# A change to a kernel

A Trainium2 kernel in Tile. Each change is traced through the code before it is run; then its result is given, and at the end why.

## The inputs

From the reference program:

~~~python
D_MODEL = 2048
BATCH = 1
SEQ = 256
DEPTH = 2
PLE_DIM = 256
D_FF = 4 * D_MODEL
EPS = 1e-6
NEG = -1e30
FORCE_BONUS = 1e6
LRU_WIDTH = D_MODEL // 2
LRU_HEADS = 16
LRU_HEAD_DIM = LRU_WIDTH // LRU_HEADS
CONV_WIDTH = 4
LRU_C = 8.0
POOL_WIDTH = D_MODEL // 2
POOL_WINDOWS = (2, 4, 8, 16)
POOL_GROUPS = len(POOL_WINDOWS)
POOL_GROUP_DIM = POOL_WIDTH // POOL_GROUPS
AB_IN = 2 * LRU_WIDTH + POOL_WIDTH
AB_MIX = LRU_WIDTH + POOL_WIDTH
N_HEADS = 16
HEAD_DIM = D_MODEL // N_HEADS
N_KV = 4
HPG = N_HEADS // N_KV
KV_WIDTH = N_KV * HEAD_DIM
CMP_LEN = 32
CMP_STRIDE = 16
CMP_HIDDEN = 512
SEL_LEN = 64
SEL_TOPN = 16
WINDOW = 512
N_BRANCH = 3
Q_BLOCK = 32
C_MIX = N_HEADS * HEAD_DIM
C_IN = C_MIX + 6 * KV_WIDTH + N_BRANCH * N_HEADS
N_EVEN = (DEPTH + 1) // 2
N_ODD = DEPTH // 2
kernel_name = 'hybrid_rglru_pool_nsa'
~~~

The reference program's inputs, by name, type and shape:

~~~text
x: float32 [1, 256, 2048]
p: float32 [2, 1, 256, 256]
ln_mix_g: float32 [2, 2048]
ab_w_in: float32 [1, 2048, 3072]
ab_conv_w: float32 [1, 4, 1024]
ab_conv_b: float32 [1, 1024]
ab_w_rgate: float32 [1, 16, 64, 64]
ab_b_rgate: float32 [1, 1024]
ab_w_igate: float32 [1, 16, 64, 64]
ab_b_igate: float32 [1, 1024]
ab_lambda: float32 [1, 1024]
ab_pool_w: float32 [1, 4, 256, 256]
ab_pool_scale: float32 [1, 1024]
ab_w_out: float32 [1, 2048, 2048]
c_w_in: float32 [1, 2048, 5168]
c_cmp_pos_k: float32 [1, 32, 128]
c_cmp_w1_k: float32 [1, 32, 128, 512]
c_cmp_w2_k: float32 [1, 512, 128]
c_cmp_pos_v: float32 [1, 32, 128]
c_cmp_w1_v: float32 [1, 32, 128, 512]
c_cmp_w2_v: float32 [1, 512, 128]
c_w_out: float32 [1, 2048, 2048]
ln_mlp_g: float32 [2, 2048]
mlp_w_up: float32 [2, 2048, 8192]
mlp_w_down: float32 [2, 8192, 2048]
ln_ple_g: float32 [2, 2048]
ple_w_gate: float32 [2, 2048, 2048]
ple_w_proj: float32 [2, 256, 2048]
ln_final_g: float32 [2048]
~~~

## The kernel

This version passes the check below. Parts that the changes do not touch are left out, as marked.

~~~python
from contextlib import ExitStack
import numpy as np
import concourse.bass as bass
import concourse.tile as tile
from concourse import mybir
from concourse._compat import with_exitstack
F32 = mybir.dt.float32
F32R = mybir.dt.float32r
AF = mybir.ActivationFunctionType
OP = mybir.AluOpType
P = 128
T = 256
D = 2048
KD = D // P
FF = 8192
NH = 16
NKV = 4
HD = 128
NC = 15
EPS = 1e-6
MASK = 1.0e33
LOWEST = -3.0e38
GELU_C = 0.7978845608028654
GELU_S = 0.044715 ** 0.5
QSCALE = HD ** -0.5
SLOPES = [2.0 ** (-0.5 * (h + 1)) for h in range(NH)]
WINDOWS = (2, 4, 8, 16)
KCAT = 528
G_MIX, G_MLP, G_PLE = 0, 32, 64
V_CONV, V_CONVB, V_BR, V_BI, V_LAM, V_POOL = 0, 32, 40, 48, 56, 64
def host_consts():
    ident = np.eye(P, dtype=np.float32)
    p = np.arange(P)[:, None]
    dmat = np.full((P, 272 + KCAT), MASK, np.float64)
    def put(at, i, keys):
        d = (i * P + p) - keys[None, :]
        dmat[:, at:at + len(keys)] = np.where(d >= 0, d, MASK)
# ... lines 38 to 47 left out
    t = np.arange(T)
    inv = np.stack([1.0 / np.minimum(t[:16] + 1, w) for w in WINDOWS])
    inv = np.broadcast_to(inv[None], (P, 4, 16))
    rowok = (np.arange(P) >= 31).astype(np.float32)[:, None]
    f = lambda a: np.ascontiguousarray(a, dtype=np.float32)
    return {"ident": ident, "dmat": f(dmat), "invc": f(inv), "rowok": f(rowok)}
def host_layout(i):
    col = lambda v: np.asarray(v).reshape(-1, P).T
    feat = lambda v: np.asarray(v).T.reshape(-1, P, T).transpose(1, 0, 2)
    c = np.ascontiguousarray
    def tiles(w):
        w = np.asarray(w)
        n = min(4, w.shape[0] // P)
        return w.reshape(-1, n, P, w.shape[1] // 512, 512).transpose(3, 0, 2, 1, 4)
    def blocks(w):
        w = np.asarray(w)
        return w.reshape(w.shape[0] // T, 2, P, 2, 2, 512).transpose(3, 0, 2, 1, 4, 5).reshape(
            2, w.shape[0] // T, P, 4, 512)
    put = {
        "x": c(np.asarray(i["x"][0]).reshape(2, P, D).transpose(1, 0, 2)),
        "xT": c(feat(i["x"][0])),
        "pT": c(np.stack([feat(v[0]) for v in i["p"]])),
        "gfin": c(np.asarray(i["ln_final_g"])[None]),
        "gains": c(np.concatenate([col(i[n]) for n in ("ln_mix_g", "ln_mlp_g", "ln_ple_g")], 1)),
# ... lines 72 to 80 left out
    for n in ("mlp_w_down", "ple_w_gate", "ple_w_proj"):
        put[n] = c(np.stack([blocks(w) for w in i[n]]))
    put["mlp_w_up"] = c(np.stack([np.stack([blocks(np.asarray(w)[:, q * D:(q + 1) * D]) for q in range(4)])
                                  for w in i["mlp_w_up"]]))
    for n in ("c_cmp_w1_k", "c_cmp_w1_v"):
# ... lines 86 to 88 left out
    put["ab_pool_w"] = c(np.asarray(i["ab_pool_w"][0]).reshape(4, 2, P, T).transpose(2, 0, 1, 3))
    for n in ("ab_w_rgate", "ab_w_igate"):
        put[n] = c(np.asarray(i[n][0]).reshape(8, 2, 64, 64).transpose(1, 2, 0, 3))
    return put
@with_exitstack
def trunk(ctx: ExitStack, tc: tile.TileContext, a: dict, out: bass.AP):
    nc = tc.nc
    pool = lambda name, bufs, **kw: ctx.enter_context(tc.tile_pool(name=name, bufs=bufs, **kw))
    cp = pool("cp", 1)
    bigp = pool("bigp", 6)
    rawp = pool("rawp", 3)
    hip = pool("hip", 4)
    lop = pool("lop", 4)
    sm = pool("sm", 2)
    psp = pool("psp", 8, space=bass.MemoryType.PSUM)
    ctx.enter_context(tc.manual_schedule())
    act, dve, pe = nc.scalar, nc.vector, nc.tensor
    def bank():
        return psp.tile([P, 512], F32, name="ps")
    def big(dt=F32R, shape=(P, 8, 512)):
        return bigp.tile(list(shape), dt, name="big")
    def utile():
        return sm.tile([P, 4, T], F32, name="u", bufs=1)
    def ttile():
        return sm.tile([P, T], F32, name="t", bufs=12)
    def bc(x, n):
        return x[:, None, :].to_broadcast([P, n, x.shape[-1]])
    gains = cp.tile([P, 96], F32, name="gains")
    h = cp.tile([P, 2, D], F32, name="h")
    ssq = cp.tile([P, 2, 4], F32, name="ssq")
    rs = cp.tile([P, 4, 2], F32, name="rs")
    jk = cp.tile([P, 512], F32, name="jk")
    vecs = cp.tile([P, 72], F32, name="vecs")
    posT = cp.tile([P, 64], F32, name="posT")
    rowok = cp.tile([P, 1], F32, name="rowok")
    ident = cp.tile([P, P], F32, name="ident")
    ones = cp.tile([P, P], F32, name="ones")
    epsb = cp.tile([P, 1], F32, name="epsb")
    acc = cp.tile([P, T], F32, name="acc")
    nc.gpsimd.memset(ones, 1.0)
    nc.gpsimd.memset(epsb, EPS)
    warm = cp.tile([P, 1], F32, name="warm")
    act.activation(warm, epsb, AF.Exp)
    nc.sync.dma_start(gains, a["gains"])
    xT = big(F32, (P, KD, T))
    def load_x(k0, k1):
        nc.sync.dma_start(xT[:, k0:k1, :], a["xT"][:, k0:k1, :])
# ... lines 136 to 139 left out
    LOOK, AHEAD, SUMS = 3, 3, 4
    def emit_dma(u):
        ld = loads[u]
        ld["raw"] = rawp.tile([P, 4, 512], F32, name="raw")
        nk, w = ld["nk"], ld["w"]
        if u >= 4:
            nc.sync.dma_start(ld["raw"][:, :nk, :w], ld["src"])
            return
        for k, n in ((0, 1), (1, 1), (2, 2)) if u == 0 else ((0, 2), (2, 2)):
            load_x(4 * u + k, 4 * u + k + n)
            nc.sync.dma_start(ld["raw"][:, k:k + n, :w], ld["src"][:, k:k + n, :])
    def dmas(upto):
        while state["dma"] < len(loads) and state["dma"] <= upto:
            emit_dma(state["dma"])
            state["dma"] += 1
    def emit_sum(s):
        if "add" in halves[s]:
            u = halves[s]["at"][0]
            dmas(u)
            halves[s]["src"] = halves[s]["add"](loads[u]["raw"])
    def emit_hi(s):
        u, k0, nk = halves[s]["at"]
        dmas(u + AHEAD - 1)
        w = loads[u]["w"]
        if "add" not in halves[s]:
            at = k0 if isinstance(k0, slice) else slice(k0, k0 + nk)
            halves[s]["src"] = loads[u]["raw"][:, at, :w]
        halves[s]["hi"] = hip.tile([P, 2, 512], F32R, name="hi")
        for k in (slice(0, 1), slice(1, nk)) if s == 0 else (slice(0, nk),):
            act.activation(halves[s]["hi"][:, k, :w], halves[s]["src"][:, k, :], AF.Copy)
    def emit_lo(s):
        lo = halves[s]["lo"] = lop.tile([P, 2, 512], F32R, name="lo")
        src = halves[s]["src"]
        nk, w = src.shape[1], src.shape[2]
        for k in (slice(0, 1), slice(1, nk)) if s == 0 else (slice(0, nk),):
            dve.tensor_tensor(lo[:, k, :w], src[:, k, :], halves[s]["hi"][:, k, :w].bitcast(F32), op=OP.subtract)
    def splits(which, upto):
        while state[which] < len(halves) and state[which] <= upto:
            {"sum": emit_sum, "hi": emit_hi, "lo": emit_lo}[which](state[which])
            state[which] += 1
    def add_load(src, fns):
        nk, w = src.shape[1], src.shape[2]
        u = len(loads)
        loads.append({"src": src, "nk": nk, "w": w})
        for n, fn in enumerate(fns):
            halves.append({"at": (u, 2 * n, min(2, nk - 2 * n))})
            steps.append(("w", len(halves) - 1, fn))
    def add_blocks(src, parts):
        u = len(loads)
        loads.append({"src": src, "nk": 4, "w": 512})
        for k0, nk, add, fn in parts:
            halves.append({"at": (u, k0, nk)} if add is None else {"at": (u, k0, nk), "add": add})
            steps.append(("w", len(halves) - 1, fn))
    def add_hook(fn):
        steps.append(("h", None, fn))
    def after(n, fn):
        later.setdefault(state["step"] + n, []).append(fn)
    def stages(n, fns, at=0, every=1.0):
        for j in range(n):
            for i, f in enumerate(fns):
                after(at + int(j * every) + i, lambda f=f, j=j: f(j))
    def run():
# ... lines 202 to 222 left out
    def linear(w, c0, groups, X, done, order=None, packed=()):
        nk = w.shape[3]
        K = w.shape[1] * nk
        order = order or range(K)
        j0 = 0
        for G in groups:
            box = {}
            def half(hi, lo, j0=j0, G=G, n0=0, box=box):
# ... lines 231 to 233 left out
                for kk in range(2):
                    x = X(order[n0 + kk])
                    first, last = n0 + kk == 0, n0 + kk == K - 1
                    for j in range(G):
                        cols = slice(j * P, (j + 1) * P)
                        if j0 in packed:
                            b = box["b"][j // 2][:, (j % 2) * T:(j % 2 + 1) * T]
                            mm = ((hi, 0), (hi, T), (lo, 0))
                            for n, (wt, x0) in enumerate(mm):
                                pe.matmul(b, lhsT=wt[:, kk, cols], rhs=x[:, x0:x0 + T], start=first and n == 0 and j % 2 == 0,
                                          stop=last and n == 2, skip_group_check=True)
# ... lines 245 to 258 left out
    class Sums:
        def __init__(self, banks):
            self.banks, self.packed, self.t = banks, banks.packed, {}
        def copy(self, j):
            if not self.packed:
                self.t[j] = ttile()
                act.activation(self.t[j], self.banks[j][:, T:], AF.Copy)
        def psum(self, j):
            return self.banks[j // 2][:, (j % 2) * T:(j % 2 + 1) * T]
        def add(self, j, dst=None):
            if self.packed:
                self.t[j] = ttile()
            dst = self.t[j] if dst is None else dst
            if self.packed:
                dve.tensor_copy(dst, self.psum(j))
            else:
                dve.tensor_tensor(dst, self.banks[j][:, :T], self.t[j], op=OP.add)
        def times(self, j, r, dst=None):
            if self.packed:
                self.t[j] = ttile()
                src = self.psum(j)
            else:
                self.add(j)
                src = self.t[j]
            dve.tensor_tensor(self.t[j] if dst is None else dst, src, r, op=OP.mult)
    def square(k):
        t = acc if k == 0 else ttile()
        act.activation(t, xT[:, k, :], AF.Square)
        return t
    def sum_up(k, t):
        if k:
            dve.tensor_tensor(acc, acc, t, op=OP.add)
    def rstd_first(st, key, at):
        std = ttile()
        def first():
            b = bank()
            pe.matmul(b[:, :T], lhsT=ones, rhs=acc, start=True, stop=True)
            act.activation(std, b[:, :T], AF.Sqrt, scale=1.0 / D, bias=epsb)
        def second():
            st[key] = sm.tile([P, T], F32, name="rstd", bufs=2)
            dve.reciprocal(st[key], std)
        after(at, first)
        after(at + 1, second)
    MS, R2, RSTD, HALF = (rs[:, i, :] for i in range(4))
    def mean_square():
        dve.tensor_reduce(MS, ssq, axis=mybir.AxisListType.X, op=OP.add)
    def r2_of():
        mean_square()
        dve.tensor_scalar(R2, MS, 1.0 / D, EPS, op0=OP.mult, op1=OP.add)
        dve.reciprocal(R2, R2)
    def rstd_of():
        mean_square()
        act.activation(RSTD, MS, AF.Sqrt, scale=1.0 / D, bias=epsb)
        dve.reciprocal(RSTD, RSTD)
        dve.tensor_scalar(HALF, RSTD, 0.5, None, op0=OP.mult)
    def spread(st, key):
        dg = ttile().rearrange("p (t n) -> p t n", n=P)
        for t in range(2):
            dve.tensor_scalar(dg[:, t], ident, RSTD[:, t:t + 1], None, op0=OP.mult)
        b = bank()
        pe.matmul(b[:, :T], lhsT=ones, rhs=dg.rearrange("p t n -> p (t n)"), start=True, stop=True)
        st[key] = sm.tile([P, T], F32, name="rstd", bufs=2)
        act.activation(st[key], b[:, :T], AF.Copy)
    def new_x(n=16):
        ts = []
        def X(k):
            while len(ts) <= k // 8:
                ts.append(big())
            return ts[k // 8][:, k % 8, :]
        X.tiles = ts
        return X
    def split_hi(dst, src, **kw):
        act.activation(dst[:, :T], src, AF.Copy, **kw)
    def split_lo(dst, src):
        dve.tensor_tensor(dst[:, T:], src, dst[:, :T].bitcast(F32), op=OP.subtract)
    W = lambda name, l=0: a[name][l]
    X0 = new_x()
    Y = new_x()
    ab = {}
    l0 = ExitStack()
    lp = l0.enter_context(tc.tile_pool(name="lp", bufs=1))
    invc = lp.tile([P, 4, 16], F32, name="invc")
    bdr = lp.tile([P, 2, 8, P], F32, name="bdr")
    nc.gpsimd.memset(bdr, 0.0)
    def load0():
        after(3, lambda: nc.scalar.dma_start(vecs, a["vecs"]))
        for i, n in enumerate(("ab_w_rgate", "ab_w_igate")):
            for s in range(2):
                after(5 + 2 * i + s, lambda i=i, s=s, n=n: nc.scalar.dma_start(
                    bdr[s * 64:(s + 1) * 64, i, :, s * 64:(s + 1) * 64], a[n][s]))
        after(10, lambda: nc.scalar.dma_start(invc, a["invc"]))
        after(11, lambda: load_pw(0))
        after(20, lambda: nc.scalar.dma_start(h, a["x"]))
        for n, (to, of) in enumerate(((posT, "posT"), (rowok, "rowok"), (ident, "ident"))):
            after(24 + 2 * n, lambda to=to, of=of: nc.scalar.dma_start(to, a[of]))
    def load_pw(q):
        ab["pw"] = lp.tile([P, 2, 2, T], F32, name="pw")
        for i in range(2):
            nc.scalar.dma_start(ab["pw"][:, i], a["ab_pool_w"][:, 2 * q + i])
    def start_x():
        squares = {}
        def early(k):
            gk = gains[:, k:k + 1]
            split_hi(X0(k), xT[:, k, :], scale=gk)
            dve.scalar_tensor_tensor(X0(k)[:, T:], xT[:, k, :], gk, X0(k)[:, :T].bitcast(F32),
                                     op0=OP.mult, op1=OP.subtract)
        def sq(k):
            squares[k] = square(k)
# ... lines 367 to 375 left out
    def lru_consts():
        gp = nc.gpsimd
        lam = vecs[:, V_LAM:V_LAM + 8]
        v = cp.tile([P, 8, 8], F32, name="lrus")
# ... lines 380 to 394 left out
        c = ab["c"] = cp.tile([P, 3, 8], F32, name="lruc")
        for i, f in enumerate((-8.0, -16.0, 8.0)):
            gp.tensor_scalar(c[:, i, :], sp, f, None, op0=OP.mult)
    def lru_done(g):
        def done(j0, banks):
            if g == 0:
                rstd_first(ab, "rstd", at=2)
                s1, s2 = big(F32, (P, 16, T)), big(F32, (P, 16, T))
                ab["hl"], ab["pool"] = s1[:, :8, :], [s1[:, 8 + 4 * i:12 + 4 * i, :] for i in range(2)]
                ab["tmp"] = [s2[:, 4 * i:4 * i + 4, :] for i in range(4)]
            xc_, a_, m_, t_ = ab["tmp"]
# ... lines 406 to 411 left out
            def put(j):
                ts.times(j, ab["rstd"], xr(j))
            def last_tap(j):
                act.activation(xc(j), xr(j), AF.Identity, scale=vec(V_CONV + 24, j), bias=vec(V_CONVB, j))
            def conv(j):
                for s in range(1, 4):
                    dve.scalar_tensor_tensor(xc(j)[:, s:], xr(j)[:, :T - s], vec(V_CONV + 8 * (3 - s), j),
                                             xc(j)[:, s:], op0=OP.mult, op1=OP.add)
                b = box[j] = bank()
                for i in range(2):
                    pe.matmul(b[:, i * T:(i + 1) * T], lhsT=bdr[:, i, 4 * g + j, :], rhs=xc(j), start=True,
                              stop=True, skip_group_check=True)
            def gates(j):
                b = box.pop(j)
                act.activation(a_[:, j, :], b[:, :T], AF.Sigmoid, bias=vec(V_BR, j))
                act.activation(t_[:, j, :], b[:, T:], AF.Sigmoid, bias=vec(V_BI, j))
            def gated(j):
                dve.tensor_tensor(xc(j), t_[:, j, :], xc(j), op=OP.mult)
            def decay(j):
                r = a_[:, j, :]
                act.activation(m_[:, j, :], r, AF.Tanh, scale=col(2, j))
                act.activation(t_[:, j, :], r, AF.Exp, scale=col(1, j))
                act.activation(r, r, AF.Exp, scale=col(0, j))
            def grown(j):
                dve.scalar_tensor_tensor(m_[:, j, :], t_[:, j, :], 1.0, m_[:, j, :], op0=OP.add, op1=OP.mult)
            def root():
                act.activation(m_, m_, AF.Sqrt)
            def scan(j):
                dve.tensor_tensor(m_[:, j, :], m_[:, j, :], xc(j), op=OP.mult)
                dve.tensor_tensor_scan(xr(j), a_[:, j, :], m_[:, j, :], 0.0, op0=OP.mult, op1=OP.add)
# ... lines 442 to 446 left out
    def pool_done(q):
        def done(j0, banks):
            ts = Sums(banks)
            bufs = ab["pool"]
            box = {"src": None}
            def scale(j):
                if j == 0:
                    box["u"] = box["src"] = utile()
                ts.times(j, ab["rstd"], box["u"][:, j, :])
            def level(lev):
                t0 = 2 if lev == 2 * q + 2 else 0
                sh = 1 << (lev - 1)
                src, dst = box["src"], bufs[lev % 2]
                dve.tensor_tensor(dst[:, t0:, sh:], src[:, t0:, sh:], src[:, t0:, :T - sh], op=OP.add)
                dve.tensor_copy(dst[:, t0:, :sh], src[:, t0:, :sh])
                box["src"] = dst
            def mean(half):
                win = 2 * q + half
                s = bufs[(win + 1) % 2][:, 2 * half:2 * half + 2, :]
                z = box["u"][:, 2 * half:2 * half + 2, :]
                e = ttile()[:, :32].rearrange("p (t n) -> p t n", n=16)
                dve.tensor_tensor(e, s[:, :, :16], bc(invc[:, win, :], 2), op=OP.mult)
                dve.tensor_tensor(e, e, z[:, :, :16], op=OP.subtract)
                dve.scalar_tensor_tensor(z, s, 1.0 / WINDOWS[win], z, op0=OP.mult, op1=OP.subtract)
                dve.tensor_copy(z[:, :, :16], e)
            def mix(half):
                b = box["b%d" % half] = bank()
                z = box["u"]
                for jc in range(2):
                    for it in range(2):
                        pe.matmul(b[:, jc * T:(jc + 1) * T], lhsT=ab["pw"][:, half, it, jc * P:(jc + 1) * P],
                                  rhs=z[:, 2 * half + it, :], start=(it == 0), stop=(it == 1),
                                  skip_group_check=True)
                if half == 1 and q == 0:
                    load_pw(1)
            def mixed_hi(half):
                for jc in range(2):
                    k = 2 * (2 * q + half) + jc
                    split_hi(Y(8 + k), box["b%d" % half][:, jc * T:(jc + 1) * T], scale=vecs[:, V_POOL + k:V_POOL + k + 1])
            def mixed(half):
                for jc in range(2):
                    k = 2 * (2 * q + half) + jc
                    dve.scalar_tensor_tensor(Y(8 + k)[:, T:], box["b%d" % half][:, jc * T:(jc + 1) * T],
                                             vecs[:, V_POOL + k:V_POOL + k + 1], Y(8 + k)[:, :T].bitcast(F32),
                                             op0=OP.mult, op1=OP.subtract)
# ... lines 492 to 497 left out
    def gelu_square(x, tmp):
        act.activation(tmp, x, AF.Square, scale=GELU_S)
    def gelu_inner(x, tmp):
        dve.scalar_tensor_tensor(tmp, tmp, 1.0, x, op0=OP.add, op1=OP.mult)
# ... lines 502 to 506 left out
            def put(j):
                ts.times(j, ab["rstd"])
                t1[j] = ttile()
            def product(j):
                dve.scalar_tensor_tensor(t1[j], t1[j], 1.0, ts.t[j], op0=OP.add, op1=OP.mult)
                dve.scalar_tensor_tensor(t1[j], t1[j], 0.5, ab["hl"][:, 4 * q + j, :], op0=OP.mult, op1=OP.mult)
            def split(j):
                split_hi(y(j), t1[j])
                split_lo(y(j), t1[j])
# ... lines 516 to 523 left out
    PLAIN, OWNR = (("Q2", "P3"), ("P4", "C4")), ("Q1", "Q5", "P7", "P6")
    ph = {}
    ph["close"] = lambda: ph["mp"].close()
    def begin():
        ph["B"], ph["sets"] = [], 0
    def tools():
        mp = ph["mp"] = ExitStack()
        pool_ = mp.enter_context(tc.tile_pool(name="mp", bufs=1))
# ... lines 532 to 535 left out
        S = big()
        one = pool_.tile([P, 2, 4, T], F32R, name="s1")
# ... lines 538 to 541 left out
        ph["pT"] = pool_.tile([P, 2, 512], F32R, name="pT")
    def slot():
        ph["nT"] += 1
        return ph["T"][ph["nT"] % 3]
    def wtiles():
        return utile().rearrange("p a b -> p (a b)").rearrange("p (n c) -> p n c", c=512), ph["w2"]
# ... lines 548 to 556 left out
        def acc_of(r):
            while len(B) <= roles[r]:
                B.append(bank())
            return B[roles[r]]
        def product(r, x, hi, lo, n, end):
            b = acc_of(r)
            x_hi, x_lo = x
            pe.matmul(b, lhsT=x_hi, rhs=hi[:, n, :], start=r not in begun, stop=False, skip_group_check=True)
            pe.matmul(b, lhsT=x_lo, rhs=hi[:, n, :], start=False, stop=False, skip_group_check=True)
            pe.matmul(b, lhsT=x_hi, rhs=lo[:, n, :], start=False, stop=end, skip_group_check=True)
            begun.add(r)
        def A(p, k, t):
            x = X(2 * p + k)
            return x[:, t * P:(t + 1) * P], x[:, T + t * P:T + (t + 1) * P]
        def plain(p, k):
            def fn(hi, lo):
                for n in range(2):
                    for t in range(2):
                        product(PLAIN[t][n], A(p, k, t), hi, lo, n, k == 1 and p == order[-1])
                if k == 1 and p == order[-1]:
                    post(w.get("w"), [[acc_of(PLAIN[t][n]) for n in range(2)] for t in range(2)])
            return fn
        def own_fns(p):
            def sx(x):
                v = ph["S"][S][p][:, x - 1, :]
                return v[:, :P], v[:, P:]
            def first(raw):
                t = w["t"] = slot()
                dve.tensor_tensor(t, raw[:, 0::3, :], raw[:, 1:2, :].to_broadcast([P, 2, 512]), op=OP.add)
                return t
            def second(raw):
                t = slot()
                dve.tensor_tensor(t[:, 0], w["t"][:, 0], raw[:, 3], op=OP.add)
                dve.tensor_tensor(t[:, 1], t[:, 0], raw[:, 2], op=OP.add)
                return t
            def fn(*what):
                def f(hi, lo):
                    for n, (r, x) in enumerate(what):
                        product(r, x() if callable(x) else sx(x), hi, lo, n, False if r in PLAIN[0] + PLAIN[1] else p == last[r])
                    if p == owned[-1] and what[0][0] == "P6":
                        for d, g in enumerate((out1, out2, out3)):
                            after(d, g)
                return f
# ... lines 600 to 603 left out
        def out1():
            w1, w2 = w["w"] = wtiles()
            for to, r in ((w1[:, 0], "Q1"), (w2[:, 0], "P7"), (w2[:, 1], "Q5")):
                act.activation(to, acc_of(r), AF.Copy)
            dve.tensor_tensor(w1[:, 1], acc_of("P6"), w1[:, 0], op=OP.subtract)
        def out2():
            w1, w2 = w["w"]
            dve.scalar_tensor_tensor(w2[:, 0], w2[:, 0], -1.0, w1[:, 1], op0=OP.mult, op1=OP.subtract)
            dve.tensor_tensor(w1[:, 1], w1[:, 1], w2[:, 1], op=OP.subtract)
        def out3():
            w1, w2 = w["w"]
            dve.scalar_tensor_tensor(w2[:, 1], w2[:, 0], -1.0, w2[:, 1], op0=OP.mult, op1=OP.subtract)
        def column(p, n):
            def fn(hi, lo):
                for k in range(2):
                    for t in range(2):
                        product(PLAIN[t][n], A(p, k, t), hi, lo, k, k == 1 and p == order[-1])
                if p == order[-1]:
                    splits("lo", state["step"] + 2)
                    by_n(n, [acc_of(PLAIN[t][n]) for t in range(2)])
            return fn
# ... lines 625 to 640 left out
    def scratch(banks, i):
        return banks[i % 2][i // 2].rearrange("p (j t) -> p j t", t=T)
    def turn(banks, i, of):
        b = scratch(banks, i)
        for j in range(2):
            for t in range(2):
                pe.transpose(b[:, j, t * P:(t + 1) * P], of(t, i // 2, (2 * i + j) % 4), ident)
    def s_sums(n, a11, a12, a21, a22):
        f = slot().rearrange("p a b -> p (a b)")[:, :n * 512].rearrange("p (i s c) -> p i s c", s=4, c=P)
        for o, x, y, op in ((0, a22, a21, OP.subtract), (1, f[:, :, 0], a11, OP.add),
                            (2, a21, a11, OP.subtract), (3, a12, f[:, :, 1], OP.subtract)):
            dve.tensor_tensor(f[:, :, o], x, y, op=op)
        return f
    TWO, THREE = ((2, 3), (0, 1, 4, 5, 2, 6, 3, 7)), ((1, 2, 3), (0, 4, 1, 5, 2, 6, 3, 7))
# ... lines 655 to 657 left out
            def wide(t):
                ht = h[:, t, n2 * 1024:(n2 + 1) * 1024].rearrange("p (n c) -> p n c", c=512)
                if r is None:
                    dve.tensor_tensor(ht, ht, w[t], op=OP.add)
                else:
                    dve.scalar_tensor_tensor(ht, w[t], r[:, t:t + 1], ht, op0=OP.mult, op1=OP.add)
            def adds(n):
                for t in range(2):
                    if r is None:
                        dve.tensor_tensor(hb(t, n), hb(t, n), banks[t][n], op=OP.add)
                    else:
                        dve.scalar_tensor_tensor(hb(t, n), banks[t][n], r[:, t:t + 1], hb(t, n), op0=OP.mult, op1=OP.add)
# ... lines 670 to 683 left out
    def x_after(n2, banks, X, gi, sx=None, at=0):
        hb = lambda t, n: h[:, t, n2 * 1024 + n * 512:n2 * 1024 + (n + 1) * 512]
        gain = lambda k: gains[:, gi + k:gi + k + 1]
        def squares(n):
            for t in range(2):
                act.activation(jk, hb(t, n), AF.Square, accum_out=ssq[:, t, 2 * n2 + n:2 * n2 + n + 1])
        def back(n):
            for i in (2 * n, 2 * n + 1):
                turn(banks, i, lambda t, n, c: hb(t, n)[:, c * P:(c + 1) * P])
        def high(i):
            for j in range(2):
                k = 8 * n2 + 2 * i + j
                split_hi(X(k), scratch(banks, i)[:, j], scale=gain(k))
        def low(i):
            for j in range(2):
                k = 8 * n2 + 2 * i + j
                dve.scalar_tensor_tensor(X(k)[:, T:], scratch(banks, i)[:, j], gain(k), X(k)[:, :T].bitcast(F32),
                                         op0=OP.mult, op1=OP.subtract)
        def keep(which):
            fx = box["fx"] = box.get("fx") or wtiles()
            for x, i in enumerate(which):
                for j in range(2):
                    act.activation(fx[len(which) - 1][:, x, j * T:(j + 1) * T], scratch(banks, i)[:, j], AF.Copy,
                                   scale=gain(2 * i + j))
        def sums(which):
            fx = box["fx"][len(which) - 1][:, :len(which)].rearrange("p i (j t) -> p i j t", t=T)
            f = s_sums(len(which), *(fx[:, :, j, t * P:(t + 1) * P] for t in range(2) for j in range(2)))
            S = ph["S"][sx][which]
            act.activation(S[:, :, :, :P], f, AF.Copy)
            after(1, lambda: dve.tensor_tensor(S[:, :, :, P:], f, S[:, :, :, :P].bitcast(F32), op=OP.subtract))
# ... lines 714 to 725 left out
    def out_sets(w, order, Y, X, gi, mid):
        for n2 in range(2):
            if n2:
                add_hook(mid)
                add_hook(tools)
            mm_set(lambda p, n2=n2: w[n2][p], order, Y, h_out(n2, None, X, gi, 0))
    def ple_load(l):
        pst = utile()[:, :2, :]
        nc.scalar.dma_start(pst, a["pT"][l])
        def split():
            for k in range(2):
                split_hi(ph["pT"][:, k, :], pst[:, k, :])
                split_lo(ph["pT"][:, k, :], pst[:, k, :])
        after(4, split)
    def mlp(l, X, Xn):
        H = new_x()
        def up_out(q, n2):
            def post(w, banks):
                W = w or wtiles()
                def adds(n):
                    for t in range(2):
                        if w:
                            dve.tensor_tensor(W[t][:, n], banks[t][n], W[t][:, n], op=OP.add)
                def relu(n):
                    for t in range(2):
                        act.activation(W[t][:, n], W[t][:, n] if w else banks[t][n], AF.Relu)
                    for t in range(2):
                        act.activation(W[t][:, n], W[t][:, n], AF.Square)
                def back(n):
                    for i in (2 * n, 2 * n + 1):
                        turn(banks, i, lambda t, n, c: W[t][:, n, c * P:(c + 1) * P])
                def high(i):
                    k = 2 * i
                    act.activation(Hs[n2][:, k:k + 2, :T], scratch(banks, i), AF.Copy)
                def low(i):
                    k = 2 * i
                    dve.tensor_tensor(Hs[n2][:, k:k + 2, T:], scratch(banks, i), Hs[n2][:, k:k + 2, :T].bitcast(F32),
                                      op=OP.subtract)
                def sums(which):
                    v = [W[t][:, len(which) - 1].rearrange("p (i j c) -> p i j c", j=2, c=P)[:, 2 - len(which):] for t in range(2)]
                    f = s_sums(len(which), v[0][:, :, 0], v[0][:, :, 1], v[1][:, :, 0], v[1][:, :, 1])
                    for x, i in enumerate(which):
                        after(1, lambda x=x, i=i: s_back(i, f[:, x]))
                        after(2, lambda i=i: s_split(i))
                def s_back(i, f):
                    b = scratch(banks, i).rearrange("p j (s n) -> p (j s) n", n=P)
                    for o in range(4):
                        pe.transpose(b[:, o], f[:, o], ident)
                def s_split(i):
                    b = scratch(banks, i).rearrange("p j (s n) -> p (j s) n", n=P)
                    S = ph["S"][1][i]
                    act.activation(S[:, :, :P], b, AF.Copy)
                    dve.tensor_tensor(S[:, :, P:], b, S[:, :, :P].bitcast(F32), op=OP.subtract)
                for n in range(2):
                    after(n, lambda n=n: (adds(n), relu(n)))
# ... lines 781 to 789 left out
        def start():
            H(15)
            Hs.extend(H.tiles)
            ple_load(l)
# ... lines 794 to 805 left out
    def ple(l, X, Xn):
        st = {}
        def proj(n2):
            def post(w, banks):
                e = st["e"]
                for t in range(2):
                    for n in range(2):
                        act.activation(e[:, t, n2 * 1024 + n * 512:n2 * 1024 + (n + 1) * 512], banks[t][n], AF.Copy, scale=0.5)
            n_set = ph["sets"]
            mm_set(lambda p: a["ple_w_proj"][l][n2][p], [0], lambda k: ph["pT"][:, k, :], post)
            ph["sets"] = n_set
        def gate(n2):
# ... lines 818 to 821 left out
            def last(n, banks):
                W = st.setdefault("W", None) or wtiles()
# ... lines 824 to 827 left out
                def add(t):
                    dve.scalar_tensor_tensor(W[t][:, n], W[t][:, n], 1.0, eb(t, n), op0=OP.add, op1=OP.mult)
                    dve.tensor_tensor(hb(t, n), hb(t, n), W[t][:, n], op=OP.add)
                    last_square(t, n2, n)
                def times_gain(t):
                    dve.tensor_tensor(hg(t, n), hb(t, n), gb(n), op=OP.mult)
# ... lines 834 to 844 left out
            def post(w, banks):
# ... lines 846 to 849 left out
                W = wtiles()
                def tanh(n):
                    for t in range(2):
                        act.activation(W[t][:, n], banks[t][n], AF.Tanh, scale=HALF[:, t:t + 1])
                def add(n):
                    for t in range(2):
                        dve.scalar_tensor_tensor(W[t][:, n], W[t][:, n], 1.0, eb(t, n), op0=OP.add, op1=OP.mult)
                        dve.tensor_tensor(hb(t, n), hb(t, n), W[t][:, n], op=OP.add)
# ... lines 858 to 864 left out
        def load_e():
            st["e"] = big(F32, (P, 2, D))
            if l == 1:
                st["g"] = big(F32, (P, 2, D))[:, 0]
                st["hg"] = big(F32, (P, 2, D))
                g = a["gfin"]
                nc.scalar.dma_start(st["g"], g.to_broadcast([P, D]))
        def last_square(t, n2, n):
            act.activation(jk, h[:, t, n2 * 1024 + n * 512:n2 * 1024 + (n + 1) * 512], AF.Square,
                           accum_out=ssq[:, t, 2 * n2 + n:2 * n2 + n + 1])
        def finish():
# ... lines 876 to 880 left out
            for t in range(2):
                r = RSTD[:, t:t + 1]
                dve.scalar_tensor_tensor(o[:, t, c], h[:, t, c], r, st["g"][:, c], op0=OP.mult, op1=OP.mult)
                b = slice(768 * t, 768 * t + 768)
                act.activation(o[:, 0, b], o[:, 0, b], AF.Copy, scale=RSTD[:, 0:1])
                nc.sync.dma_start(out[:, 0, b], o[:, 0, b])
            nc.sync.dma_start(out[:, :, c], o[:, :, c])
            for t in range(2):
                b = slice(768 * t, 768 * t + 768)
                dve.tensor_scalar(o[:, 1, b], o[:, 1, b], RSTD[:, 1:2], None, op0=OP.mult)
                nc.sync.dma_start(out[:, 1, b], o[:, 1, b])
        add_hook(load_e)
        for n2 in range(2):
            post, last = gate(n2)
            mm_set(lambda p, n2=n2: a["ple_w_gate"][l][n2][p], range(8), X, post, between={4: lambda n2=n2: proj(n2)},
                   hooks={5: rstd_of} if n2 == 0 else {}, by_n=last if l == 1 and n2 == 1 else None)
        add_hook(ph["close"])
    X1 = new_x()
    begin()
    out_sets(a["ab_w_out"], [*range(4, 8), *range(4)], Y, X1, G_MLP, mid=l0.close)
    X2 = new_x()
    mlp(0, X1, X2)
    X3 = new_x()
    ple(0, X2, X3)
    l1 = ExitStack()
    at = {}
    def open1():
        kp = l1.enter_context(tc.tile_pool(name="kp", bufs=1))
        at["kp"] = kp
        at["kcat"] = kp.tile([P, NKV, KCAT], F32, name="kcat")
        vv = big(F32, (P, 4096))
        at["vs"], at["vw"] = (vv[:, i * 1024:(i + 1) * 1024].rearrange("p (g i d) -> p g i d", i=2, d=P)
                              for i in range(2))
        at["w2"] = [vv[:, 2048 + i * 512:2560 + i * 512].rearrange("p (c d) -> p c d", d=P) for i in range(2)]
        at["gcols"] = vv[:, 3072:3840].rearrange("p (k c) -> p k c", c=48)
        at["vc"] = kp.tile([P, NKV, P], F32, name="vc")
        at["dm"] = kp.tile([P, 272 + KCAT], F32, name="dm")
        at["gates"] = kp.tile([P, 2, 3 * NH], F32, name="gates")
        nc.gpsimd.memset(at["kcat"][:, :, 271:272], 0.0)
        nc.gpsimd.memset(at["vc"][0:16], 0.0)
        nc.scalar.dma_start(at["dm"], a["dmat"])
        for i, n in enumerate(("c_cmp_w2_k", "c_cmp_w2_v")):
            nc.scalar.dma_start(at["w2"][i], a[n])
        nc.scalar.dma_start(at["gcols"], a["c_w_gates"])
    def blocks_done(which):
        def done(j0, banks):
            if which == 0:
                after(0, lambda: spread(at, "rstd"))
                at["blkt"] = big(F32, (P, 4, 32, NC))
            blk = at["blk%d" % which] = big(F32R, (P, 32, P))
            nc.gpsimd.memset(blk[:, :, 60:64].bitcast(F32), 0.0)
            nc.gpsimd.memset(blk[:, :, 124:128].bitcast(F32), 0.0)
            ts = Sums(banks)
            tmp = {}
            def put(g):
                ts.times(g, at["rstd"])
                z = ts.t[g]
                src = bass.AP(tensor=z.tensor, offset=z[:, 0:1].offset, ap=[list(z.ap[0]), [1, 32], [16, NC]])
                pos = posT[:, 32 * which:32 * which + 32, None].to_broadcast([P, 32, NC])
                tmp[g] = at["blkt"][:, g]
                dve.tensor_tensor(tmp[g], src, pos, op=OP.add)
            def high(g):
                act.activation(blk[:, :, g * NC:(g + 1) * NC], tmp[g], AF.Copy)
            def low(g):
                dve.tensor_tensor(blk[:, :, 64 + g * NC:64 + (g + 1) * NC], tmp[g],
                                  blk[:, :, g * NC:(g + 1) * NC].bitcast(F32), op=OP.subtract)
            stages(4, [ts.copy, put, high, low], at=1)
        return done
    def compress_steps(which):
        w1 = a["c_cmp_w1_k" if which == 0 else "c_cmp_w1_v"]
        box = {}
        def half(hi, lo, l0_):
# ... lines 953 to 955 left out
            for ll in range(2):
                l_ = l0_ + ll
                for n, w in enumerate((hi, lo)):
                    pe.matmul(box["b"], lhsT=blk[:, l_, :], rhs=w[:, ll, :], start=(l_ == 0 and n == 0),
                              stop=(l_ == 31 and n == 1), skip_group_check=True)
            if l0_ == 30:
                s = utile()[:, :2, :].rearrange("p a b -> p (a b)")
                act.activation(s, box["b"], AF.Copy)
                after(1, lambda: compress_out(which, s))
        for l4 in range(0, 32, 4):
            yield w1[l4 // 4], [lambda hi, lo, q=l4 + 2 * n: half(hi, lo, q) for n in range(2)]
    def compress_out(which, s):
        b = bank()
        bv = b.rearrange("p (c r) -> p c r", r=P)
        for c in range(4):
            pe.transpose(bv[:, c, :], s[:, c * P:(c + 1) * P], ident)
        x, t1 = (ttile().rearrange("p (c r) -> p c r", r=64) for _ in range(2))
        act.activation(t1, bv[:, :, 64:], AF.Copy)
        def one():
            dve.tensor_tensor(x, bv[:, :, :64], t1, op=OP.add)
            gelu_square(x, t1)
        def two():
            gelu_inner(x, t1)
            act.activation(t1, t1, AF.Tanh, scale=GELU_C)
        def three():
            dve.scalar_tensor_tensor(x, t1, 1.0, x, op0=OP.add, op1=OP.mult)
# ... lines 982 to 985 left out
    def compress_kv(which, x):
        w2 = at["w2"][which]
        b = bank()
        if which == 0:
            for c in range(4):
                pe.matmul(b[:, :64], lhsT=w2[:, c, :], rhs=x[:, c, :], start=(c == 0), stop=(c == 3))
            act.activation(at["kcat"][:, :, 256:271], b[:, :60].rearrange("p (g n) -> p g n", n=NC),
                           AF.Copy, scale=0.5)
        else:
            for g in range(NKV):
                for c in range(4):
                    pe.matmul(b[:NC, g * P:(g + 1) * P], lhsT=x[:, c, g * NC:(g + 1) * NC], rhs=w2[:, c, :],
                              start=(c == 0), stop=(c == 3), skip_group_check=True)
            act.activation(at["vc"][:NC], b[:NC, :].rearrange("p (g d) -> p g d", d=P), AF.Copy, scale=0.5)
    def keys_done(which):
        def done(j0, banks):
            ts = Sums(banks)
            kcat = at["kcat"]
            def put(g):
                if which == 0:
                    ts.times(g, at["rstd"], kcat[:, g, 272:528])
                else:
                    ts.add(g)
                    for i, to in ((1, 0), (0, 128)):
                        r = slice(i * P, (i + 1) * P)
                        dve.tensor_tensor(kcat[:, g, to:to + P], ts.t[g][:, r], at["rstd"][:, r], op=OP.mult)
            stages(4, [ts.copy, put], at=1)
        return done
    def values_done(name):
        def done(j0, banks):
            ts = Sums(banks)
            def put(g):
                ts.times(g, at["rstd"])
            def tr(g):
                b = box[g] = bank()
                for i in range(2):
                    pe.transpose(b[:, i * P:(i + 1) * P], ts.t[g][:, i * P:(i + 1) * P], ident)
            def back(g):
                act.activation(at[name][:, g], box.pop(g)[:, :T].rearrange("p (i d) -> p i d", d=P), AF.Copy)
            box = {}
            stages(4, [ts.copy, put, tr, back], at=1)
        return done
    def gate_cols():
        raw = at["gcols"]
        w = at["gw"] = big(F32R, (P, KD, P))
        for c in (3 * NH, 64 + 3 * NH):
            nc.gpsimd.memset(w[:, :, c:c + 16].bitcast(F32), 0.0)
        act.activation(w[:, :, :48], raw, AF.Copy)
        dve.tensor_tensor(w[:, :, 64:112], raw, w[:, :, :48].bitcast(F32), op=OP.subtract)
    def gate_mm():
        b = bank()
        for k in range(KD):
            pe.matmul(b, lhsT=at["gw"][:, k, :], rhs=X3(k), start=(k == 0), stop=(k == KD - 1))
        t = ttile()
        g = ttile()
        act.activation(t, b[:, T:], AF.Copy)
        def one():
            dve.tensor_tensor(g, b[:, :T], t, op=OP.add)
            dve.tensor_tensor(g, g, at["rstd"], op=OP.mult)
        after(0, one)
        after(1, lambda: gate_tr(g))
    def gate_tr(g):
        gates = at["gates"]
        b = bank()
        for i in range(2):
            pe.transpose(b[:, i * P:(i + 1) * P], g[:, i * P:(i + 1) * P], ident)
        bv = b[:, :T].rearrange("p (i c) -> p i c", c=P)
        act.activation(gates, bv[:, :, 64:112], AF.Copy)
        dve.tensor_tensor(gates, bv[:, :, :48], gates, op=OP.add)
        act.activation(gates, gates, AF.Tanh, scale=0.5)
        dve.tensor_scalar(gates, gates, 0.5, 0.5, op0=OP.mult, op1=OP.add)
        dve.tensor_scalar(gates[:, 0, :NH], gates[:, 0, :NH], rowok, None, op0=OP.mult)
    O = new_x()
    def queries_done(h0, banks):
        if h0 == 0:
            aw = big(F32, (P, 4096))
            at["q"] = aw[:, :1024].rearrange("p (j t) -> p j t", t=T)
            at["s"] = [[aw[:, 1024 + 800 * n:1296 + 800 * n], aw[:, 1296 + 800 * n:1824 + 800 * n]] for n in range(2)]
            at["pt"] = aw[:, 2624:3392].rearrange("p (b c) -> p b c", b=2)
            at["pc"] = aw[:, 3392:3648]
        n = 2 * len(banks)
        for j in range(n):
            hh = h0 + j
            st = {}
            def put(hh=hh, j=j):
                dve.scalar_tensor_tensor(at["q"][:, hh % 4, :], banks[j // 2][:, (j % 2) * T:(j % 2 + 1) * T],
                                         QSCALE / SLOPES[hh], at["rstd"], op0=OP.mult, op1=OP.mult)
            after(0, put)
            every = 1 if h0 + n == NH else 8 // n
            first = (0 if every == 1 else 1) + every * j
            for d, f in enumerate((att_scores, att_max, att_exp, att_scale, att_values, att_out)):
                after(first + d, lambda f=f, hh=hh, st=st: f(hh, st))
            after(first + (5 if every == 1 else 6), lambda hh=hh, st=st: split_lo(O(hh), st["o"][:, :T]))
    SEG = ((0, 128, 144, 272), (0, 256, 272, 528))
    BRANCH = (2, 0, 1)
    def att_scores(hh, st):
        kcat = at["kcat"][:, hh // 4, :]
        q = at["q"][:, hh % 4, :]
        st["p"] = at["s"][hh % 2]
        b0, b1 = bank(), bank()
        pe.matmul(b0[:, :272], lhsT=q[:, :P], rhs=kcat[:, 128:400], start=True, stop=True, skip_group_check=True)
        pe.matmul(b0[:, 272:288], lhsT=q[:, P:], rhs=kcat[:, 256:272], start=True, stop=True, skip_group_check=True)
        pe.matmul(b1[:, :256], lhsT=q[:, P:], rhs=kcat[:, 0:256], start=True, stop=True, skip_group_check=True)
        pe.matmul(b1[:, 256:], lhsT=q[:, P:], rhs=kcat[:, 272:528], start=True, stop=True, skip_group_check=True)
        st["b"] = ((b0[:, 0:128], b0[:, 128:144], b0[:, 144:272]), (b1[:, :256], b0[:, 272:288], b1[:, 256:]))
    def att_max(hh, st):
        dm = at["dm"]
        mz = st["mz"] = sm.tile([P, 3, 2, 3], F32, name="mz", bufs=4)
        for i in range(2):
            for x in range(3):
                seg = slice(SEG[i][x], SEG[i][x + 1])
                off = slice(272 * i + SEG[i][x], 272 * i + SEG[i][x + 1])
                c = BRANCH[x]
                dve.tensor_tensor_reduce(st["p"][i][:, seg], st["b"][i][x], dm[:, off], SLOPES[hh], LOWEST,
                                         OP.subtract, OP.max, mz[:, 0, i, c:c + 1])
        dve.tensor_scalar(mz[:, 0], mz[:, 0], -1.0, None, op0=OP.mult)
    def att_exp(hh, st):
        mz = st["mz"]
        for i in range(2):
            for x in range(3):
                s = st["p"][i][:, SEG[i][x]:SEG[i][x + 1]]
                c = BRANCH[x]
                act.activation(s, s, AF.Exp, bias=mz[:, 0, i, c:c + 1], accum_out=mz[:, 1, i, c:c + 1])
    def att_scale(hh, st):
        mz = st["mz"]
        dve.reciprocal(mz[:, 2], mz[:, 1])
        dve.tensor_tensor(mz[:, 2], mz[:, 2], at["gates"][:, :, hh::NH], op=OP.mult)
        for i in range(2):
            for x in range(3):
                s = st["p"][i][:, SEG[i][x]:SEG[i][x + 1]]
                f = mz[:, 2, i, BRANCH[x]:BRANCH[x] + 1]
                dve.tensor_scalar(s, s, f, None, op0=OP.mult)
        s0, s1 = st["p"]
        b0, b1 = st["b"] = bank(), bank()
        tr = pe.transpose
        tr(b0[:, 0:128], s0[:, 144:272], ident)
        tr(b0[:, 128:256], s1[:, 272:400], ident)
        tr(b0[:, 256:384], s1[:, 400:528], ident)
        tr(b0[:16, 384:512], s0[:, 128:144], ident)
        tr(b1[:, 0:128], s0[:, 0:128], ident)
        tr(b1[:, 128:256], s1[:, 128:256], ident)
        tr(b1[:, 256:384], s1[:, 0:128], ident)
        tr(b1[:16, 384:512], s1[:, 256:272], ident)
    def att_values(hh, st):
        g = hh // 4
        b0, b1 = st["b"]
        pt, pc = at["pt"], at["pc"]
        act.activation(pt[:, 0, :], b0[:, :384], AF.Copy)
        act.activation(pc[:16, :P], b0[:16, 384:512], AF.Copy)
        dve.tensor_copy(pt[:, 1, :], b1[:, :384])
        dve.tensor_copy(pc[:16, P:], b1[:16, 384:512])
        b = st["o"] = bank()
        ops = [(at["vs"][:, g, 0, :], pt[:, 0, 0:256], 0), (at["vw"][:, g, 0, :], pt[:, 1, 0:256], 0),
               (at["vc"][:16, g, :], pc[:16, :], 0),
               (at["vs"][:, g, 1, :], pt[:, 0, 256:384], P), (at["vw"][:, g, 1, :], pt[:, 1, 256:384], P)]
        for n, (v, x, c0) in enumerate(ops):
            pe.matmul(b[:, c0:T], lhsT=v, rhs=x, start=(n == 0), stop=(n == len(ops) - 1),
                      skip_group_check=True)
    def att_out(hh, st):
        split_hi(O(hh), st["o"][:, :T])
    wc = a["c_w_in"]
    add_hook(open1)
    linear(wc, 2048, [4], X3, blocks_done(0), packed=[0])
    linear(wc, 2560, [4], X3, blocks_done(1))
    cs = [compress_steps(0), compress_steps(1)]
    def interleaved(c0, done, comp):
        s0, l0_, h0 = len(steps), len(loads), len(halves)
        linear(wc, c0, [4], X3, done)
        own = []
        for u in range(l0_, len(loads)):
            own.append((loads[u], [fn for kind, s, fn in steps[s0:] if halves[s]["at"][0] == u]))
        del steps[s0:], loads[l0_:], halves[h0:]
        for ld, fns in own:
            add_load(ld["src"], fns)
            got = next(comp, None)
            if got is not None:
                add_load(*got)
    interleaved(3072, keys_done(0), cs[0])
    interleaved(4096, keys_done(1), cs[0])
    interleaved(3584, values_done("vs"), cs[1])
    add_hook(gate_cols)
    interleaved(4608, values_done("vw"), cs[1])
    add_hook(gate_mm)
    linear(wc, 0, [4, 4, 4, 2, 2], X3, queries_done, packed=range(16))
    X4 = new_x()
    begin()
    out_sets(a["c_w_out"], range(8), O, X4, G_MLP + 16, mid=l1.close)
    X5 = new_x()
    mlp(1, X4, X5)
    ple(1, X5, None)
    run()
def kernel(**inputs):
# ... lines 1178 to 1182 left out
    for n, v in given.items():
        arrays[f"in_{n}"] = v
        aps[n] = nc.dram_tensor(f"in_{n}", v.shape, mybir.dt.from_np(v.dtype), kind="ExternalInput").ap()
    out = nc.dram_tensor("out_0", (P, 2, D), F32, kind="ExternalOutput").ap()
# ... lines 1187 to 1192 left out
~~~

## The check

Each version is built for the chip and then run in the instruction-level simulator with its race detector on. The run must end, and the outputs must be finite and agree with the reference within bounds. A version can fail by a data race, a semaphore race, a deadlock, NaN or inf, wrong values, a read of memory that it has not written, or a refusal by the build. The simulator fills memory that was never written with NaN and refuses most reads of bytes that still belong to an earlier tile. Tile gives a tile its slot at its first write; tiles of one tag take their slots in the order in which the code first writes them, while other ready work may be reordered; a deadlock over slots is found when the kernel is built.

## Change 1, to the kernel above

~~~diff
--- before.py
+++ after.py
@@ -107,6 +107,7 @@
         return psp.tile([P, 512], F32, name="ps")
     def big(dt=F32R, shape=(P, 8, 512)):
         return bigp.tile(list(shape), dt, name="big")
+    small = {}
     def utile():
         return sm.tile([P, 4, T], F32, name="u", bufs=1)
     def ttile():
@@ -1061,8 +1062,11 @@
             aw = big(F32, (P, 4096))
             at["q"] = aw[:, :1024].rearrange("p (j t) -> p j t", t=T)
             at["s"] = [[aw[:, 1024 + 800 * n:1296 + 800 * n], aw[:, 1296 + 800 * n:1824 + 800 * n]] for n in range(2)]
-            at["pt"] = aw[:, 2624:3392].rearrange("p (b c) -> p b c", b=2)
-            at["pc"] = aw[:, 3392:3648]
+            pt = big(F32R, (P, 4096))
+            at["pt"] = pt[:, :1024]
+            at["near"] = aw[:, 2624:2880], aw[:, 2880:3136]
+            at["v"] = pt[:, 1024:3072].rearrange("p (s b g d) -> p s b g d", s=2, b=2, g=NKV)
+            split_values()
         n = 2 * len(banks)
         for j in range(n):
             hh = h0 + j
@@ -1078,6 +1082,11 @@
             after(first + (5 if every == 1 else 6), lambda hh=hh, st=st: split_lo(O(hh), st["o"][:, :T]))
     SEG = ((0, 128, 144, 272), (0, 256, 272, 528))
     BRANCH = (2, 0, 1)
+    def split_values():
+        v = at["v"]
+        for b, x in enumerate((at["vs"], at["vw"])):
+            after(b, lambda b=b, x=x: act.activation(v[:, 0, b], x[:, :, 0, :], AF.Copy))
+            after(b + 1, lambda b=b, x=x: dve.tensor_tensor(v[:, 1, b], x[:, :, 0, :], v[:, 0, b].bitcast(F32), op=OP.subtract))
     def att_scores(hh, st):
         kcat = at["kcat"][:, hh // 4, :]
         q = at["q"][:, hh % 4, :]
@@ -1120,24 +1129,26 @@
         tr = pe.transpose
         tr(b0[:, 0:128], s0[:, 144:272], ident)
         tr(b0[:, 128:256], s1[:, 272:400], ident)
-        tr(b0[:, 256:384], s1[:, 400:528], ident)
-        tr(b0[:16, 384:512], s0[:, 128:144], ident)
-        tr(b1[:, 0:128], s0[:, 0:128], ident)
-        tr(b1[:, 128:256], s1[:, 128:256], ident)
-        tr(b1[:, 256:384], s1[:, 0:128], ident)
+        tr(b0[:, 256:384], s0[:, 0:128], ident)
+        tr(b0[:, 384:512], s1[:, 128:256], ident)
+        tr(b1[:, 0:128], s1[:, 400:528], ident)
+        tr(b1[:, 128:256], s1[:, 0:128], ident)
+        tr(b1[:16, 256:384], s0[:, 128:144], ident)
         tr(b1[:16, 384:512], s1[:, 256:272], ident)
     def att_values(hh, st):
         g = hh // 4
         b0, b1 = st["b"]
-        pt, pc = at["pt"], at["pc"]
-        act.activation(pt[:, 0, :], b0[:, :384], AF.Copy)
-        act.activation(pc[:16, :P], b0[:16, 384:512], AF.Copy)
-        dve.tensor_copy(pt[:, 1, :], b1[:, :384])
-        dve.tensor_copy(pc[:16, P:], b1[:16, 384:512])
         b = st["o"] = bank()
-        ops = [(at["vs"][:, g, 0, :], pt[:, 0, 0:256], 0), (at["vw"][:, g, 0, :], pt[:, 1, 0:256], 0),
-               (at["vc"][:16, g, :], pc[:16, :], 0),
-               (at["vs"][:, g, 1, :], pt[:, 0, 256:384], P), (at["vw"][:, g, 1, :], pt[:, 1, 256:384], P)]
+        far, (near, cmp) = at["pt"], at["near"]
+        act.activation(far[:, :512], b0, AF.Copy)
+        act.activation(near, b1[:, :T], AF.Copy)
+        dve.tensor_copy(cmp[:16, :], b1[:16, T:])
+        dve.tensor_tensor(far[:, 512:], b0, far[:, :512].bitcast(F32), op=OP.subtract)
+        ops = [(at["vc"][:16, g, :], cmp[:16, :], 0)]
+        ops += [(at[n][:, g, 1, :], near[:, i * P:(i + 1) * P], P) for i, n in enumerate(("vs", "vw"))]
+        for i in range(2):
+            x = far.rearrange("p (s b c) -> p s b c", s=2, b=2)[:, :, i]
+            ops += [(at["v"][:, 0, i, g], x[:, 0], 0), (at["v"][:, 1, i, g], x[:, 0], 0), (at["v"][:, 0, i, g], x[:, 1], 0)]
         for n, (v, x, c0) in enumerate(ops):
             pe.matmul(b[:, c0:T], lhsT=v, rhs=x, start=(n == 0), stop=(n == len(ops) - 1),
                       skip_group_check=True)
~~~

### Trace

1. The diff, hunk by hunk.
 - Hunk 1 adds `small = {}`, a Python dict that none of the printed lines use.
 - Hunk 2, in `queries_done` for `h0 == 0`: removes the `at["pt"]` and `at["pc"]` views of `aw`. It adds a tile `pt = big(F32R, (P, 4096))` of tag `big` in `bigp`, with views `at["pt"]` (columns 0 to 1023) and `at["v"]` (1024 to 3071), and `at["near"]` as two views of `aw` (2624 to 3135). It calls `split_values()`.
 - Hunk 3 adds `split_values`: ACT and VectorE writes into `at["v"]`, read from `vs` and `vw`, which live in `vv`.
 - Hunk 4, `att_scale` and `att_values`: reorders the eight transposes over banks `b0` and `b1`, changes the evacuation into `far`, `near`, `cmp`, and replaces five matmuls by nine.

2. Transpose placement. `keys_done(1)` puts window keys of tile 1 at `kcat` 0 to 127 and tile 0 at 128 to 255. `s0` covers `kcat` 128 to 399, so `s0[0:128]` is window tile 0 and `s0[144:272]` is selection tile 0. `s1[0:128]` is window tile 1, `s1[128:256]` window tile 0, `s1[272:400]` selection tile 0, `s1[400:528]` selection tile 1.
 The new `b0` holds selection tile 0 for both query tiles (columns 0 to 255), then window tile 0 for both (256 to 511). `b1` holds selection tile 1, window tile 1, then the two compressed blocks on 16 partitions. Each bank is filled to exactly 512 columns.

3. Does `ops` pair weights and values rightly? `far` is 1024 wide, s=2 by b=2 by c=256. The slice `[:, :, i]` gives hi `x[:, 0]` and lo `x[:, 1]` for i=0 selection, i=1 window. `at["v"][:, 0, 0, g]` is `vs` block 0 and `[:, 0, 1, g]` is `vw` block 0. The three products are hi·hi, lo·hi and hi·lo.
 `near[:, 0:128]` meets `vs` block 1 and `near[:, 128:256]` meets `vw` block 1, both written at output columns 128 to 255. The first matmul, `vc` with `cmp[:16, :]`, covers all 256 columns with `start=True`, so later ones accumulate over bits that it set. The pairing closes on `for i, n in enumerate(("vs", "vw"))`.

4. Are the new bytes written before they are read? `cmp[:16, :]` is written by `dve.tensor_copy(cmp[:16, :], b1[:16, T:])`, and only 16 rows are read. `near` is written whole from `b1[:, :T]`, and the 128-partition transposes filled those columns. `far[:, :512]` comes from ACT, and `far[:, 512:]` from VectorE with one PSUM input, `b0`, and one SBUF input, as the Trainium skill's PSUM page permits (at most one PSUM tensor input per VectorE instruction).
 `v` is split at offsets 0, 1 and 2; the first `att_values` is at offset 1 + 4 = 5 from the same call. `vs` and `vw` come from groups that end before the queries.

5. Extents inside the tiles. The `s` views end at 1024 + 800 + 800 = 2624, where `near` starts; `cmp` ends at 3136, below 4096. `v` needs 2·2·4·128 = 2048 columns, and 3072 − 1024 = 2048. These close by arithmetic.

6. Does the extra `big` fit in the pool's slots? `bigp = pool("bigp", 6)` gives six slots under the one tag `big`. A slot is taken at the first write and returned only after the last access. Tiles alive during the queries:
 - `X3`: two tiles, made by `new_x`. `linear(wc, 0, [4, 4, 4, 2, 2], X3, queries_done, ...)` reads `X(order[n0 + kk])` over all 16 k in every group, the last one included.
 - `vv`: one tile. `at[n][:, g, 1, :]` still reads `vs` and `vw` for every head up to 15.
 - `aw`: one tile, holding `q`, `s`, `near`, read to head 15.
 - `pt`: one tile, new, holding `far` and `v`, read to head 15.
 - `O`: two tiles, created lazily: tile 0 at `O(0)`, tile 1 at `O(8)`.
 `blkt`, the two `blk` tiles and `gw` serve the compression and `gate_mm`, whose uses precede or fade out early in the queries; even with all of them released the sum is 2 + 1 + 1 + 1 + 2 = 7. Before the change it was 6, exactly the slot count.

7. Do all seven really overlap? One group has K = 16 and each `half` takes `for kk in range(2)`, so a group is 8 weight steps. Counting from the first query step: group 1 ends near step 8, group 2 at 16, group 3 (heads 8 to 11) at 24, group 4 (heads 12, 13) at 32, group 5 (heads 14, 15) at 40. The pace `8 // n` agrees with 8 steps per group.
 First trip, head 0: `first` = 1, `att_out` at offset 5, so `O(0)` is written near step 14. It takes slot six beside `X3`·2, `vv`, `aw`, `pt`.
 Middle trip, head 8: queued near step 24, `first` = 1, `att_out` near step 30. `split_hi(O(hh), st["o"][:, :T])` calls `ts.append(big())` and is the first write of `O` tile 1, the seventh.
 Last trip: `X3` tile 0 is read through about step 35 and tile 1 through about step 39, since `X3(0)` to `X3(15)` are all operands of group 5. Neither is free at step 30.

8. Can any slot come free while ACT waits at `O(8)`? `vv`, `aw` and `pt` are read by head 15, whose scores need the group 5 banks. `O` tile 0 is read by `out_sets` after all queries. Only `X3` could be returned, through the matmuls of groups 4 and 5.
 Those matmuls need `hi` tiles from ACT: `emit_hi` issues `act.activation(halves[s]["hi"]...)`, with `LOOK` = 3 and four `hip` slots. So when `att_out(8)` is issued, `hi` tiles exist only a few steps ahead, up to about step 33 or 34, while the X3 tile 0 reads go on to about step 35. Under `tc.manual_schedule()` ScalarE issues its instructions in the order in which the kernel wrote them, so the later `hi` copies stand behind the blocked write.

9. Could reordering rescue it? `tc.manual_schedule()` is entered at the top. Even if ACT copies moved ahead, VectorE's `split_lo` of head 8 would still wait for the blocked write, ahead of the later `lo` subtractions. `run` and part of `linear` are left out, but the step distances come from printed lines: `att_out(8)` lies about ten steps before the final read of `X3`.

10. Weighing. The arithmetic, layouts, operand legality and initialisation all closed. The slot count did not: seven simultaneous tiles of tag `big` for six slots, with ACT waiting for `X3` to be released by matmuls that wait for ACT. This is a cycle fixed by the program order, so the forecast is a deadlock, found over slots when the kernel is built.

Verdict before the run: it deadlocks (chance of passing: 4 in 100).

### Result

The version deadlocked.

~~~text
DeadlockException: Deadlock detected!
Tile big_11667 (needed by I-11668, InstActivation from kernel.py::332) is waiting for a slot of tag 'big' (without tag= or offset=, a tile's tag is its name) of pool 'bigp' (bufs=6); all of that tag's slots are held by big_10567, big_10568, big_10831, big_8308, big_8643, big_8697.
Tile raw_11787 (needed by I-11788, InstDMACopy from kernel.py::147) is waiting for a slot of tag 'raw' (without tag= or offset=, a tile's tag is its name) of pool 'rawp' (bufs=3); all of that tag's slots are held by raw_11520, raw_11608, raw_11697.
If the tiles on a line above must be live at the same time, raise bufs= for their tag or give some of them another tag.
  line 1198, in kernel: with tile.TileContext(nc) as tc:
~~~

## Trying a fix

Steps 6 to 8 found it: `big_11667`, needed by I-11668 at line 332 (`split_hi`), is the seventh `big`; six tiles hold `bufs=6`. `raw_11787` only queues behind. The added `pt` set it off. Repair: drop `aw`, rehousing its contents in idle `vv` columns, `u` and `jk`.

~~~diff
--- before.py
+++ after.py
@@ -915,4 +915,5 @@
         at["w2"] = [vv[:, 2048 + i * 512:2560 + i * 512].rearrange("p (c d) -> p c d", d=P) for i in range(2)]
         at["gcols"] = vv[:, 3072:3840].rearrange("p (k c) -> p k c", c=48)
+        at["vv"] = vv
         at["vc"] = kp.tile([P, NKV, P], F32, name="vc")
         at["dm"] = kp.tile([P, 272 + KCAT], F32, name="dm")
@@ -1060,10 +1061,10 @@
     def queries_done(h0, banks):
         if h0 == 0:
-            aw = big(F32, (P, 4096))
-            at["q"] = aw[:, :1024].rearrange("p (j t) -> p j t", t=T)
-            at["s"] = [[aw[:, 1024 + 800 * n:1296 + 800 * n], aw[:, 1296 + 800 * n:1824 + 800 * n]] for n in range(2)]
+            vv = at["vv"]
+            at["q"] = utile()
+            at["s"] = [[vv[:, 2048 + 800 * n:2320 + 800 * n], vv[:, 2320 + 800 * n:2848 + 800 * n]] for n in range(2)]
             pt = big(F32R, (P, 4096))
             at["pt"] = pt[:, :1024]
-            at["near"] = aw[:, 2624:2880], aw[:, 2880:3136]
+            at["near"] = vv[:, 3648:3904], jk[:, :T]
             at["v"] = pt[:, 1024:3072].rearrange("p (s b g d) -> p s b g d", s=2, b=2, g=NKV)
             split_values()
~~~

The live `big` tiles become two of `X3`, `vv`, `pt` and two of `O`: six. Scores end at 2048 + 1600 = 3648 and `near` at 3904, inside 4096. The risk is reuse: `w2` must be read before head 0 writes its scores and `gcols` before head 1 writes its scores, and the single `u` and `jk` must be idle through head 15. The printed steps put compression several steps earlier and the next squares later, though `run` is left out. No space is added. Chance of passing: 85 in 100.

The patched version passed the check.

The run confirms that the patched version builds and passes with six `big` tiles, and that `vv`, `u` and `jk` hold the moved data without a reported fault; it was not run on a chip. The patch cures the shortage. `q` now holds the only `u` slot, so the next `u` waits for head 15's scores, the last to read `q`; the next write of `jk` likewise waits for head 15's last read of `cmp`. "`raw_11787` only queues behind": the message has it waiting for a `raw` slot, and the link is inferred through the left-out `run`.

## Why change 1 failed

Tiles of one tag share that tag's `bufs` slots, and a tile keeps its slot until its last use. The first half of this is stated in the message; the trace supplies the second. Before the change, `at["pt"]` and `at["pc"]` were views inside `aw`, so they took no slot of their own, and the second `O` tile, created lazily by `ts.append(big())`, took the sixth. After the change `pt` holds a slot of its own, so the second `O` tile is the seventh. Its first write waits for a tile whose last use comes later in the code, such as an `X3` tile that the last query group still reads.

On a chip. The build stops while the instructions are being ordered, so no program exists and nothing reaches a chip.

The trace in hindsight. The forecast was right, by the real cause. Steps 6 and 7 decided it, and their count holds. The message settles that all six slots are held and that an activation waits for one; which tile each number is comes from the code. Step 8 did not name the waiting `raw` tile. The step counts in steps 7 and 8, such as head 8 near step 30, assume a pace set by left-out lines of `linear` and `run`, and the message does not confirm them. The patched version passes once `aw` is gone, which fits the count of one tile too many.

To carry over. When a change adds a tile to a tag whose slots are all in use, list every tile of that tag live at the same time, including ones created lazily later such as the second tile of `new_x`, and compare with `bufs`.
